# A change to a kernel

A Trainium2 kernel in raw Bass. Each change is traced through the code before it is run; then its result is given, and at the end why.

## The inputs

From the reference program:

~~~python
D_MODEL = 1024
BATCH = 1
SEQ = 128
DEPTH = 2
DEC_BATCH = 1
DEC_SEQ = 256
PAST_LEN = 128
GRID_W = 64
HEAD_DIM = 64
DIFF_HEADS = 4
GQA_HEADS = 8
GQA_KV_HEADS = 2
GQA_GROUP = GQA_HEADS // GQA_KV_HEADS
DIFF_WIDTH = DIFF_HEADS * 2 * HEAD_DIM
GQA_WIDTH = GQA_HEADS * HEAD_DIM
KV_WIDTH = GQA_KV_HEADS * HEAD_DIM
MIX_WIDTH = DIFF_WIDTH + GQA_WIDTH
IN_COLS = 3 * DIFF_WIDTH + GQA_WIDTH + 2 * KV_WIDTH
IN_SPLITS = (DIFF_WIDTH, 2 * DIFF_WIDTH, 3 * DIFF_WIDTH,
             3 * DIFF_WIDTH + GQA_WIDTH, 3 * DIFF_WIDTH + GQA_WIDTH + KV_WIDTH)
D_FF = 2816
N_EXPERTS = 8
TOP_K = 2
N_DENSE = (DEPTH + 1) // 2
N_MOE = DEPTH // 2
Q_BLOCK = 128
ROPE_THETA = 10000.0
EPS = 1e-6
DEEPNORM_ALPHA = (2 * DEPTH) ** 0.25
DEEPNORM_BETA = (8 * DEPTH) ** -0.25
kernel_name = "hybrid_diffusion_diffattn_gqa_moe_step"
~~~

The reference program's inputs, by name, type and shape:

~~~text
x_prompt: float32 [1, 128, 1024]
x_sample: float32 [1, 256, 1024]
cache_a_k: float32 [1, 2, 128, 4, 2, 64]
cache_a_v: float32 [1, 2, 128, 4, 128]
cache_b_k: float32 [1, 2, 128, 2, 64]
cache_b_v: float32 [1, 2, 128, 2, 64]
c: float32 [1, 1024]
c_ctx: float32 [1024]
w_ada: float32 [2, 1024, 6144]
b_ada: float32 [2, 6144]
w_in: float32 [2, 1024, 2304]
w_out: float32 [2, 1024, 1024]
diff_lambda: float32 [2, 4, 64]
diff_subln: float32 [2, 128]
qk_norm_gain: float32 [2, 2, 64]
ln_gain: float32 [2, 2, 1024]
ln_bias: float32 [2, 2, 1024]
w_ffn_gate: float32 [1, 1024, 2816]
w_ffn_up: float32 [1, 1024, 2816]
w_ffn_down: float32 [1, 2816, 1024]
w_router: float32 [1, 1024, 8]
w_moe_gate: float32 [1, 8, 1024, 2816]
w_moe_up: float32 [1, 8, 1024, 2816]
w_moe_down: float32 [1, 8, 2816, 1024]
~~~

## The kernel

This version passes the check below. Parts that the changes do not touch are left out, as marked.

~~~python
import math
from contextlib import ExitStack
import numpy as np
import concourse.bass as bass
from concourse import mybir
F32 = mybir.dt.float32
F32R = mybir.dt.float32r
I32 = mybir.dt.int32
ALU = mybir.AluOpType
ACT = mybir.ActivationFunctionType
AX = mybir.AxisListType.X
P = 128
D = 1024
KD = D // P
DEPTH = 2
NT = 3
HD = 64
DH, GH, GKV = 4, 8, 2
DW = DH * 2 * HD
GW = GH * HD
KVW = GKV * HD
COLS = 3 * DW + GW + 2 * KVW
AQ, AK, AV, BQ, BK, BV = 0, DW, 2 * DW, 3 * DW, 3 * DW + GW, 3 * DW + GW + KVW
F = 2816
FC = 256
# ... lines 26 to 30 left out
SCALE = HD ** -0.5
TOKENS = NT * P
CT = 32
GU_SLOTS = 3
# ... lines 35 to 41 left out
PIECE_COLS = [(0, 512), (512, 512), (1024, 512), (1536, 512), (2048, 256)]
C_ID, C_UP, C_ONES = 0, 128, 256
# ... lines 44 to 55 left out
SLOTS_PADDED = 1152
FS = 512
NSUPER = 6
# ... lines 59 to 69 left out
T_KIND, T_BASE, T_REST, T_PART, T_ROW, T_EVEN, T_ODD = [TABLE * k for k in range(7)]
ROWS_MAX = 1248
# ... lines 72 to 82 left out
def blocks_of(groups, tail, partner):
    out = [(0, P * g, 2 * g, 0) for g in range(groups)]
    if tail:
        out.append((tail, P * groups, 2 * groups, 0))
    if partner:
        out.append((partner, WIDEST, 2 * groups + (tail > 0), 1))
# ... lines 89 to 102 left out
def subs_of(steps, blocks):
    out, place = [], {}
    last = {step[0:1] + step[4:5]: k for k, step in enumerate(steps) if blocks[step[3]][0] == 0}
    for k in range(1, len(steps) + 1):
        new = []
        for kind, m, count in (("gu", k, 4), ("d", k - 1, 2)):
            if 0 < m < len(steps):
                n, at, sc, b, h = steps[m]
                if blocks[b][0] == 0 and (kind, n, h) not in place:
                    new.append(((last[n, h] + (kind == "d"), kind == "d"), kind, count, n, at, sc, h))
        for _, kind, count, n, at, sc, h in sorted(new):
# ... lines 114 to 126 left out
def part_view(parts, sub):
    kind, _, _, at, sc, h, j = sub
    if kind == "d":
        pos, r = d_granule(at, sc, 2 * h + j)
    elif sc < NSUPER - 1:
# ... lines 132 to 135 left out
def half_view(buffers, pos, r):
    at = (2 * (pos % GRANULES) + r) % HALVES
    return buffers[:, D * at:D * at + D]
def whole_view(buffers, pos):
    at = 2 * (pos % GRANULES) % HALVES
    return buffers[:, D * at:D * at + 2 * D]
def sub_view(buffers, sub):
    kind, _, _, at, sc, h, j = sub
# ... lines 144 to 160 left out
    kind = "gu" if q < (4 if sc < NSUPER - 1 else 2) else "d"
# ... lines 162 to 176 left out
def shape_constants():
# ... lines 178 to 186 left out
    n_freq = HD // 4
# ... lines 188 to 193 left out
    c[:, C_COS:C_COS + 2 * HD] = np.cos(ang).reshape(2, P, HD).transpose(1, 0, 2).reshape(P, -1)
    c[:, C_SIN:C_SIN + 2 * HD] = (np.sin(ang) * sign).reshape(2, P, HD).transpose(1, 0, 2).reshape(P, -1)
# ... lines 196 to 212 left out
ACT_PARTS = 8 + 6 + NT
def ada_expands_before(j):
    return [0, 1, 2, 3, 4, 6, 8, 9, 10, 11, 12, 12][j]
def build(nc, x_prompt, x_sample, cache_a_k, cache_a_v, cache_b_k, cache_b_v, c, c_ctx, w_ada,
          b_ada, w_in, w_out, diff_lambda, diff_subln, qk_norm_gain, ln_gain, ln_bias, w_ffn_gate,
# ... lines 218 to 220 left out
    with ctx:
        def sb(name, shape, dt=F32):
            return ctx.enter_context(nc.sbuf_tensor(name, shape, dt))
        def sb_two(name, shape):
            with nc.sbuf_tensor(name, shape, F32) as values:
                pass
            return values, sb(name + "_parts", shape, F32R)
# ... lines 228 to 235 left out
        PIECES = ["cache_a", "gate2_rows", "gu_ring", "d_ring", "scratch", "qkv"]
        PIECE_WIDTHS = [D * k for k in (1, 1, 12, 6, 9, 8)]
        ring = sb_pieces(["ring"], [HALVES * D], F32, False)[0]
        even_parts = sb_pieces([f"even_parts{g}" for g in range(17)], [2 * D] * 16 + [D], F32R, False)
        odd_parts = sb_pieces([f"odd_parts{g}" for g in range(17)], [D] + [2 * D] * 16, F32R, False)
        cache_a, gate2_rows, gu_ring, d_ring, scratch, qkv_flat = sb_pieces(PIECES, PIECE_WIDTHS, F32, False)
# ... lines 242 to 245 left out
        cache_a = cache_a[:, :].rearrange("p (a d) -> p a d", a=2)
        gate2_rows = gate2_rows[:, :].rearrange("p (a d) -> p a d", a=2)
        ring_parts = ([[a[:, 0:D], a[:, D:2 * D], a[:, :]] for a in even_parts[:16]] + [[even_parts[16][:, :], odd_parts[0][:, :]]]
                      + [[a[:, 0:D], a[:, D:2 * D], a[:, :]] for a in odd_parts[1:]])
        cst, cst_parts = sb_two("cst", [P, C_END])
        x = sb("x", [P, NT, D])
        hT, hT_parts = sb_two("hT", [P, KD, TOKENS])
        qkv = qkv_flat[:, 0:NT * COLS].rearrange("p (i d) -> p i d", i=NT)
        small = sb("small", [P, 1152])
        cache_b = small[:, 0:2 * KVW].rearrange("p (a d) -> p a d", a=2)
        o, o_parts = sb_two("o", [P, NT, D])
        gate = sb("gate", [P, 2, D])
# ... lines 258 to 272 left out
        rinv = sb("rinv", [P, 4, 2])
# ... lines 274 to 315 left out
        prob = scratch[:, 5632:7168].rearrange("p (s c k) -> p s c k", s=2, c=2)
        proj_w_hi = d_ring_parts
        out_w_hi = scratch_parts[:, 0:2048]
        proj_in_hi = scratch_parts[:, 5632:8704].rearrange("p (k t) -> p k t", k=KD)
        pT = scratch[:, 7168:8704].rearrange("p (s c k) -> p s c k", s=2, c=2)
# ... lines 321 to 329 left out
        ln_par = o_flat[:, 0:2 * D].rearrange("p (a d) -> p a d", a=2)
        mixed = o_flat[:, 2 * D:3 * D]
        early_rows = small[:, 0:D]
        hT_hi = o_parts[:, :, :].rearrange("p i d -> p (i d)")[:, 0:2 * D].rearrange("p (k t) -> p k t", k=KD)
        hidT_hi_e = cst_parts[:, C_COS:C_COS + 512].rearrange("p (s f) -> p s f", s=2)
        hidT_lo_e = [cst_parts[:, C_UP:C_UP + 256], pairs_parts[:, :, :].rearrange("p a q -> p (a q)")[:, 0:256]]
        ln_par_first = [qkv_flat[:, 6144:7168], cache_a[:, :, :].rearrange("p a d -> p (a d)")]
        ln_par_dense = [qkv_flat[:, 6144:7168], gate2_rows[:, :, :].rearrange("p a d -> p (a d)")]
        ln_par_end = [half_view(ring, 17, 0), half_view(ring, 17, 1)]
        mixed_end = hT[:, :, :].rearrange("p k t -> p (k t)")[:, 0:D]
# ... lines 340 to 342 left out
        before = small[:, 7 * NE * NE:8 * NE * NE].rearrange("p (a e) -> p a e", a=NE)
# ... lines 344 to 346 left out
        hi_slots = ([o_parts[:, 2, :], ada_rows_parts[:, :], squares_parts[:, :]]
                    + [qkv_flat_parts[:, 4096 + D * j:4096 + D * j + D] for j in range(4)])
        first_pick = o_flat[:, 0:NT * P].rearrange("p (i t) -> p i t", i=NT)
        h_rows = qkv_flat[:, 4096:4096 + NT * D].rearrange("p (i d) -> p i d", i=NT)
        y_sb = qkv_flat[:, 4096:4096 + HELD * D].rearrange("p (b d) -> p b d", b=HELD)
        late_rows = y_sb
        h_table = nc.dram_tensor("h_table", (SLOTS_PADDED, D), F32, kind="Internal").ap()
        x_kept = nc.dram_tensor("x_kept", (P, NT * D), F32, kind="Internal").ap()
        y_rows = nc.dram_tensor("y_rows", (ROWS_MAX + 4 * P, D), F32, kind="Internal").ap()
        ps = ctx.enter_context(nc.psum_tensor("ps", [P, 8, 512], F32))
        ident = cst[:, C_ID:C_ID + P]
# ... lines 358 to 361 left out
        ln_loaded = sem("ln_loaded")
        gu_landed = [sem(f"gu_landed{k}") for k in range(GU_SLOTS)]
# ... lines 364 to 394 left out
        oT_mm = sem("oT_mm")
        out_mm = sem("out_mm")
# ... lines 397 to 404 left out
        input_hi = sem("input_hi")
        input_lo = sem("input_lo")
# ... lines 407 to 454 left out
        y_stored = sem("y_stored")
        out_ready = [sem(f"out_ready{i}") for i in range(NT)]
        gu_plan = []
        def ada_piece(l, j):
            src = w_ada[l].rearrange("(p k) n -> p k n", k=KD)[:, :, 512 * j:512 * j + 512]
            gu_plan.append((("w", src, 512), (ada_mm, 12 * l + j + 1)))
        DENSE = NT * NCH
        for l in range(DEPTH):
            for j in range(4):
                ada_piece(l, j)
            for n, (c0, w) in enumerate(PIECE_COLS[m] for m in ORDER):
                src = w_in[l].rearrange("(k p) n -> p k n", p=P)[:, :, c0:c0 + w]
                gu_plan.append((("w", src, w), (qkv_mm, 15 * l + 3 * n + 3)))
# ... lines 468 to 475 stand in the diff
        n_static = len(gu_plan)
# ... lines 477 to 484 stand in the diff
        def ln_rows(e):
            return {0: ln_par_first, 1: ln_par_dense, 3: ln_par_end}.get(e, [ln_par[:, 0, :], ln_par[:, 1, :]])
        def piece_view(k, w=512):
            return gu_ring[:, gu_slot[k], 0:KD * w].rearrange("p (k n) -> p k n", k=KD)
        def chunk_view(slot):
            return gu_ring[:, slot, :].rearrange("p (k a f) -> p k a f", k=KD, a=2)
        def down_view(slot):
            return d_ring[:, slot, :].rearrange("p (f n) -> p f n", f=2)
        def gate_up_src(wg, wu, ch):
            return [w.rearrange("(k p) f -> p k f", p=P)[:, :, FC * ch:FC * ch + FC] for w in (wg, wu)]
        def down_src(wd, ch):
            return wd[FC * ch:FC * ch + FC, :].rearrange("(f p) n -> p f n", p=P)
        def proj_half(l, h):
            piece = h // 2 if h < 10 else 5 + (h - 10) // 2
            w = PIECE_COLS[ORDER[piece]][1] if piece < 5 else 512
            k = first_gu[l] + (4 + piece if piece < 5 else 17 + piece - 5)
# ... lines 501 to 506 stand in the diff
            if part == 2:
                return d_ring[:, ch % D_SLOTS, :], d_ring_parts[:, ch % D_SLOTS, :], hi
            k, c = gu_slot[dense_gu + ch], slice(2048 * part, 2048 * part + 2048)
            return gu_ring[:, k, c], gu_ring_parts[:, k, c], hi
        def piece_bank(l, j):
            return [0, 1, 7, 6][j] if l and j < 4 else 7
        def parts_at(s):
            return [3] if s == 1 else [4, 5] if s == 2 else [s + 3] if s + 3 < DENSE else []
        def expert_loop(eng, at_top, run):
            on = [eng.engine]
            name = f"experts_{eng.engine.name}"
            count = nc.alloc_registers(f"{name}_t", engines=on)
            nc.regs_mov(count, 0)
# ... lines 520 to 522 left out
            with nc.body(f"{name}_top", valid_engines=on):
                t = nc.snap(count, min_val=0, max_val=NE - 1)
                variant = eng.value_load(sched[0:1, bass.ds(t + T_KIND, 1)], min_val=0, max_val=last)
                def hint(lo, hi):
                    if lo == hi:
                        ahead.append(eng.mark_branch_hint_location())
# ... lines 529 to 550 left out
            nc.switch_bb(f"{name}_end")
        block = ctx.enter_context(nc.Block())
        @block.sync
        def _(sp):
            def load_chunk(slot, wg, wu, ch):
                for a, src in enumerate(gate_up_src(wg, wu, ch)):
                    sp.dma_start(chunk_view(slot)[:, :, a, :], src).then_inc(gu_landed[slot], 16)
            last_user = [None] * GU_SLOTS
            for k, ((kind, src, w), release) in enumerate(gu_plan):
                slot = gu_slot[k]
                if last_user[slot] is not None:
                    sp.wait_ge(*last_user[slot])
                last_user[slot] = release
                if kind == "w":
# ... lines 565 to 570 stand in the diff
                        if ch == 0:
                            sp.wait_ge(out_mm, 6)
                        if ch >= D_SLOTS:
                            sp.wait_ge(chunk_done, ch - D_SLOTS + 1)
                        sp.dma_start(down_view(ch % D_SLOTS), down_src(w_ffn_down[0], ch)).then_inc(
                            d_landed[ch % D_SLOTS], 16)
            def load_granule(experts, pos):
                kind, sc, q, _ = granule_of(pos)
                e = experts[sc % 2]
                landed = ring_landed[pos]
                if kind == "gu":
                    nk, w = (2, FS) if sc < NSUPER - 1 else (4, FC)
                    for a, src in enumerate((w_moe_gate[0, e], w_moe_up[0, e])):
                        sp.dma_start(whole_view(ring, pos).rearrange("p (k a f) -> p k a f", k=nk, a=2)[:, :, a, :],
                                     src.rearrange("(k p) f -> p k f", p=P)[:, nk * q:nk * q + nk, FS * sc:FS * sc + w]
                                     ).then_inc(landed, 16)
                else:
                    for f in range(2):
                        r0 = FS * sc + FC * q + P * f
                        sp.dma_start(half_view(ring, pos, f), w_moe_down[0, e][r0:r0 + P, :]).then_inc(landed, 16)
            def freed(t, pos):
                kind, _, _, k = granule_of(pos)
                if kind == "gu":
                    sp.wait_ge(gu_freed, t * GU_GRANULES + (k + 1))
                elif pos == GRANULES - 1:
                    sp.wait_ge(y_mm, t * HELD + HELD)
                else:
                    sp.wait_ge(d_freed, t * D_GRANULES + (k + 1))
            def experts_of(t):
                return [sp.value_load(sched[0:1, bass.ds(t + at, 1)], min_val=0, max_val=NE - 1)
                        for at in (T_EVEN, T_ODD)]
            sp.wait_ge(out_mm, 12)
            for pos in range(1, 10):
                load_granule((0, 0), pos)
            sp.wait_ge(ada_expanded, 32)
            load_granule((0, 0), 0)
            sp.wait_ge(stored, 128)
            for pos in range(10, AHEAD):
                load_granule((0, 0), pos)
            sp.wait_ge(sched_ready, 1)
            with nc.Fori(0, NE - 1, engines=[sp.engine], hint_back_edge=True) as t:
# ... lines 612 to 623 left out
            for i in range(NT):
                sp.wait_ge(out_ready[i], 1)
                dst = y_prompt[0] if i == 0 else y_sample[0][P * (i - 1):P * i, :]
                sp.dma_start(dst, x[:, i, :]).then_inc(y_stored, 16)
            sp.wait_ge(y_stored, 16 * NT)
        @block.gpsimd
        def _(pool):
# ... lines 631 to 637 left out
            def load_params(l):
                src = [(lam_in[:, :, :], diff_lambda[l].rearrange("a d -> (a d)").partition_broadcast(P)
# ... lines 640 to 643 left out
                       (cache_a[:, 0, :], cache_a_k[0, l].rearrange("t h c d -> t (h c d)")),
                       (cache_a[:, 1, :], cache_a_v[0, l].rearrange("t h d -> t (h d)")),
                       (cache_b[:, 0, :], cache_b_k[0, l].rearrange("t h d -> t (h d)")),
                       (cache_b[:, 1, :], cache_b_v[0, l].rearrange("t h d -> t (h d)"))]
                for dst, s in src:
# ... lines 649 to 660 left out
            pool.dma_start(x[:, 0, :], x_prompt[0]).then_inc(first_loaded, 16)
            pool.dma_start(x[:, 1:3, :], x_sample[0].rearrange("(i p) d -> p i d", p=P)).then_inc(first_loaded, 16)
            pool.dma_start(w_rt[:, :, :], w_router[0].rearrange("(k p) e -> p k e", p=P)).then_inc(router_loaded, 16)
            for l in range(DEPTH):
                if l == 0:
                    load_params(0)
                rstds(3, 8)
                rstds(3, 2)
                pool.wait_ge(post_done, 10 * l + 10)
                pool.wait_ge(qkv_copied, 15 * l + 15)
                pool.dma_start(new_a_k[0, l].rearrange("t h c d -> t (h c d)"), qkv[:, 0, AK:AV]).then_inc(stored, 16)
                pool.dma_start(new_a_v[0, l].rearrange("t h d -> t (h d)"), qkv[:, 0, AV:BQ]).then_inc(stored, 16)
                pool.dma_start(new_b_k[0, l].rearrange("t h d -> t (h d)"), qkv[:, 0, BK:BV]).then_inc(stored, 16)
# ... lines 674 to 679 stand in the diff
                if l == 0:
                    pool.wait_ge(ada_mm, 12)
                    pool.dma_start(bada[0:12, :], b_ada[1].rearrange("(j n) -> j n", n=512)).then_inc(bada_loaded, 16)
                    pool.wait_ge(ada_expanded, 16)
                    load_ln(0, 1)
                    load_params(1)
                    for r0 in range(0, SLOTS_PADDED, P):
                        pool.dma_start(h_table[r0:r0 + P, :].rearrange("r (c f) -> r c f", f=P),
                                       cst[:, C_ONES:C_ONES + P].unsqueeze(1).broadcast_to([P, KD, P])
                                       ).then_inc(table_cleared, 16)
                    for r0 in range(0, ROWS_MAX, P):
                        tall = min(P, ROWS_MAX - r0)
                        pool.dma_start(y_rows[r0:r0 + tall, :].rearrange("r (c f) -> r c f", f=P),
# ... lines 693 to 735 left out
        def _(act):
# ... lines 737 to 748 left out
            def split_proj_weight(l, h):
                k, value, _, hi = proj_half(l, h)
                act.wait_ge(gu_landed[gu_slot[k]], gu_value[k])
                if h == PROJ_HALVES - 1:
                    act.wait_ge(s_mm, UNITS * (l + 1))
                elif h >= 3:
# ... lines 755 to 758 left out
                elif l:
                    act.wait_ge(out_mm, 6 * l)
                act.activation(hi, value, ACT.Copy).then_inc(weight_hi, 1)
            def split_ffn_weight(q):
                ch, part = divmod(q, 3)
                value, _, hi = ffn_part(q)
                if part < 2:
                    k = dense_gu + ch
                    act.wait_ge(gu_landed[gu_slot[k]], gu_value[k])
# ... lines 768 to 779 left out
            def modulate_tile(l, i):
                cd = min(i, 1)
                s, hi = (0, proj_in_hi) if l else (1, ffn_in_hi)
                act.wait_ge(x_turned, NT * l + i + 1)
                act.wait_ge(ada_exp_copied, 20 if l else 12)
                for kc in range(KD):
                    src = ps[:, 2 * i + kc // 4, P * (kc % 4):P * (kc % 4) + P]
                    ins = act.activation(hT[:, kc, P * i:P * i + P], src, ACT.Identity, bias=mod[:, 2 * s, kc, cd:cd + 1],
# ... lines 788 to 790 left out
                act.activation(hi[:, :, P * i:P * i + P], hT[:, :, P * i:P * i + P], ACT.Copy).then_inc(input_hi, 1)
            def modulate(l, which):
                h = l
                hi = None if which else proj_in_hi
                for kc in range(KD):
                    if kc % 2:
                        if hi is not None:
                            act.wait_ge(hT_dve, 4 * h + kc // 2 + 1)
                            act.activation(hi[:, kc, :], hT[:, kc, :], ACT.Copy).then_inc(input_hi, 1)
                        continue
# ... lines 801 to 808 left out
                    if hi is not None:
                        act.wait_ge(hT_act, 4 * h + kc // 2 + 1)
                        act.activation(hi[:, kc, :], hT[:, kc, :], ACT.Copy).then_inc(input_hi, 1)
            def copy_qkv(l, place):
                n = ORDER[place]
                c0, w = PIECE_COLS[n]
                for i in range(NT):
                    q = 15 * l + 3 * place + i
                    act.wait_ge(qkv_mm, q + 1)
                    dst, src = qkv[:, i, c0:c0 + w], ps[:, (3 * place + i) % 4, 0:w]
                    if n == 3:
                        dst = dst.rearrange("p (h g d) -> p g h d", g=GKV, d=HD)
                        src = src.rearrange("p (g h d) -> p g h d", g=GKV, d=HD)
                    act.activation(dst, src, ACT.Copy).then_inc(qkv_copied, 1)
# ... lines 823 to 833 left out
            def exps(l, v):
                u = UNITS * l + v
                i, _ = tile_of_unit(v)
                nk = P if i == 0 else 3 * P
# ... lines 838 to 840 left out
                for cc in range(2):
                    ins = act.activation(prob[:, v % 2, cc, 0:nk], ps[:, 2 * (v % 2) + cc, 0:nk], ACT.Exp,
                                         bias=nbias[:, v % 2, cc:cc + 1], scale=SCALE,
                                         accum_out=rsum[:, v % 4, cc:cc + 1])
                ins.then_inc(exp_done, 1)
            def copy_pT(l, v):
                u = UNITS * l + v
                i, pr = tile_of_unit(v)
                nk = P if i == 0 else 3 * P
# ... lines 850 to 852 left out
                cc = 1 if pr >= 4 else 0
                act.activation(pT[:, v % 2, cc, 0:nk], ps[:, 4 + cc, 0:nk], ACT.Copy).then_inc(pT_act, 1)
# ... lines 855 to 872 left out
            for l in range(DEPTH):
# ... lines 874 to 893 left out
                        split_proj_weight(l, 2 * n + 4)
                    copy_qkv(l, n)
                    copy_qt(l, gs)
                for v in range(UNITS + 1):
                    if v < UNITS:
                        exps(l, v)
                    if v < 6 and v % 3 == 2:
                        copy_ada_row(l, 4 + v // 3)
                    if v >= 9 and v % 3 == 0:
                        copy_ada_row(l, 3 + v // 3)
                    if v >= 1:
                        copy_pT(l, v - 1)
                    if v >= UNITS - 3:
# ... lines 907 to 915 stand in the diff
                    split_ffn_weight(0)
                    split_ffn_weight(1)
                    modulate_tile(0, 0)
                    modulate_tile(0, 1)
                copy_second_gate(l)
                if l:
                    modulate(l, 1)
                else:
                    silu(0, 0, FC)
                    split_ffn_weight(2)
                    for s in range(1, DENSE + 1):
                        copy_hiddenT(s - 1, s - 1, FC)
                        if s == 1:
# ... lines 929 to 949 left out
            def next_rows(t):
                base, rest, part = [act.value_load(sched[0:1, bass.ds(t + at, 1)], min_val=0, max_val=SLOTS_PADDED - w)
# ... lines 952 to 955 left out
                load_row_block(bass.ds(part, 64), 64, 64, 2)
# ... lines 957 to 969 left out
            def expert(t, ng, tail, partner):
# ... lines 971 to 977 left out
                def silu_step(k):
                    _, _, sc, b, _ = steps[k]
                    rows, f = step_shape(sc, blocks[b][0])
                    act.wait_ge(gu_mm, s0 + (k + 1))
                    act.activation(hid_e[0:rows, k % 2, 0:f], ps[0:rows, 6 + k % 2, 0:f], ACT.Silu).then_inc(
# ... lines 983 to 1012 left out
                for k in range(1 if ng else 0, len(steps) + 1):
                    if k:
                        copy_turned(k - 1)
                    if k < len(steps):
# ... lines 1017 to 1026 left out
                        elif k == 2:
# ... lines 1028 to 1043 left out
                rows = [act.value_load(sched[0:1, bass.ds(t + (T_ROW + role), 1)], min_val=0, max_val=ROWS_MAX)
# ... lines 1045 to 1047 left out
                for n, k in enumerate(sorted(ends)):
# ... lines 1049 to 1054 left out
                    elif kind == 2:
# ... lines 1056 to 1062 left out
                for b, (kind, _, _, role) in enumerate(blocks):
                    tall = {0: P, 1: 32, 2: 64}[kind]
                    row = rows[role] + (0 if role else P * b)
# ... lines 1066 to 1089 left out
        def _(dve):
            chain = [0]
            n_rstd = [0]
            def link(ins):
                chain[0] += 1
                ins.then_inc(dve_step, 1)
                dve.wait_ge(dve_step, chain[0])
            def rstd_of(width, mean_scale, src, meanwhile=lambda: None):
                dve.tensor_scalar(var_in[:, 0:width], src, mean_scale, EPS, ALU.mult, ALU.add).then_inc(var_ready, 1)
# ... lines 1099 to 1118 left out
            def input_rest(dst, value, hi):
                n_input[0] += 1
                dve.wait_ge(input_hi, n_input[0])
                dve.tensor_tensor(dst, value, hi.bitcast(F32), ALU.subtract).then_inc(input_lo, 1)
            def tile_rest(l, i):
                part = (slice(None), slice(None), slice(P * i, P * i + P))
                input_rest(hT_parts[part], hT[part], (proj_in_hi if l else ffn_in_hi)[part])
            def modulate(l, which):
                h = l
                hi = None if which else proj_in_hi
                dve.wait_ge(ada_exp_copied, 16 * l + (12 if which else 4))
                for kc in range(1, KD, 2):
# ... lines 1131 to 1136 left out
                    if hi is not None:
                        for q in ([0] if kc == 1 else [kc - 2, kc - 1]):
                            input_rest(hT_parts[:, q, :], hT[:, q, :], hi[:, q, :])
                if hi is not None:
                    input_rest(hT_parts[:, KD - 1, :], hT[:, KD - 1, :], hi[:, KD - 1, :])
            def rope(i, c0, heads):
                w = heads * HD
                v = qkv[:, i, c0:c0 + w].rearrange("p (h d) -> p h d", d=HD)
                v4 = qkv[:, i, c0:c0 + w].rearrange("p (h a s d) -> p h a s d", a=2, s=2, d=16)
                ta = rope_a[:, 0:w].rearrange("p (h d) -> p h d", d=HD)
                tb = rope_b[:, 0:w].rearrange("p (h a s d) -> p h a s d", a=2, s=2, d=16)
                cos = cst[:, C_COS + HD * (i - 1):C_COS + HD * i].unsqueeze(1).broadcast_to([P, heads, HD])
                sin = cst[:, C_SIN + HD * (i - 1):C_SIN + HD * i].rearrange("p (a s d) -> p a s d", a=2, s=2)
# ... lines 1150 to 1155 left out
                return dve.tensor_tensor(v, ta, rope_b[:, 0:w].rearrange("p (h d) -> p h d", d=HD), ALU.add)
# ... lines 1157 to 1165 left out
            def post(l, n, i):
                dve.wait_ge(qkv_copied, 15 * l + 3 * ORDER.index(n) + i + 1)
                c0 = {0: AQ, 1: AK, 3: BQ, 4: BK}[n]
                heads = {0: 8, 1: 8, 3: GH, 4: GKV}[n]
                ins = None
                if n >= 3:
                    v = qkv[:, i, c0:c0 + heads * HD].rearrange("p (h d) -> p h d", d=HD)
                    ins = head_norm(v, heads, HD, qk_gain[:, n - 3, :], 1.0)
                    if i:
                        link(ins)
                if i:
                    ins = rope(i, c0, heads)
# ... lines 1178 to 1189 left out
            def row_max(l, v):
                u = UNITS * l + v
                i, _ = tile_of_unit(v)
                nk = P if i == 0 else 3 * P
                dve.wait_ge(s_mm, u + 1)
                b = 2 * (v % 2)
                link(dve.tensor_reduce(smax[:, v % 2, :], ps[:, b:b + 2, 0:nk], AX, ALU.max))
                dve.tensor_scalar(nbias[:, v % 2, :], smax[:, v % 2, :], -SCALE, None, ALU.mult).then_inc(max_done, 1)
            def combine(l, v):
                u = UNITS * l + v
                i, pr = tile_of_unit(v)
                nk = P if i == 0 else 3 * P
                dve.wait_ge(exp_done, u + 1)
                ins = dve.reciprocal(rinv[:, v % 4, :], rsum[:, v % 4, :])
                if pr < 4:
                    link(ins)
                    link(dve.scalar_tensor_tensor(out=rlam[:, :], in0=rinv[:, v % 4, 1:2],
                                                  scalar=rsum[:, v % 4, 0:1], in1=neg_lam[:, :],
                                                  op0=ALU.mult, op1=ALU.mult))
# ... lines 1209 to 1214 stand in the diff
                i, pr = tile_of_unit(v)
                nk = P if i == 0 else 3 * P
                if pr >= 4:
                    dve.wait_ge(pT_mm, u + 1)
                    dve.tensor_copy(pT[:, v % 2, 0, 0:nk], ps[:, 4, 0:nk]).then_inc(pT_dve, 1)
            def copy_o(l, v):
                u = UNITS * l + v
                i, pr = tile_of_unit(v)
                dve.wait_ge(o_mm, u + 1)
                if pr < 4:
# ... lines 1225 to 1235 stand in the diff
                if v < 3 or step > 3:
                    return
                v3 = o[:, i, 0:DW].rearrange("p (h d) -> p h d", d=2 * HD)
                sq = squares[:, 0:DW].rearrange("p (h d) -> p h d", d=2 * HD)
                if step == 0:
                    dve.wait_ge(o_copied, UNITS * l + v + 1)
                    link(dve.tensor_tensor(sq, v3, v3, ALU.mult))
                elif step == 1:
                    link(dve.tensor_reduce(var_in[:, 0:DH], sq, AX, ALU.add))
                    dve.tensor_scalar(var_in[:, 0:DH], var_in[:, 0:DH], 1.0 / (2 * HD), EPS, ALU.mult,
                                      ALU.add).then_inc(var_ready, 1)
                elif step == 2:
                    n_rstd[0] += 1
                    dve.wait_ge(rstd_ready, n_rstd[0])
                    link(dve.tensor_tensor(v3, v3, rstd[:, 0:DH].unsqueeze(2).broadcast_to([P, DH, 2 * HD]),
                                           ALU.mult))
                else:
                    lam_init = 0.8 - 0.6 * math.exp(-0.3 * l)
                    link(dve.scalar_tensor_tensor(out=v3, in0=v3, scalar=1.0 - lam_init,
                                                  in1=subln[:, :].unsqueeze(1).broadcast_to([P, DH, 2 * HD]),
# ... lines 1256 to 1294 left out
            for l in range(DEPTH):
# ... lines 1296 to 1325 left out
                    if 2 <= v < UNITS + 2:
                        copy_pT(l, v - 2)
                    if v >= 3:
                        copy_o(l, v - 3)
                    q, r = divmod(v, 3)
                    if 3 <= v < UNITS + 3:
                        norm_part(l, v - 3)
                    if q < 2 and r == 2:
                        copy_expansion(l, EXPAND_OF[4 + q][0])
                    if 1 <= q <= 8 and r == 0:
                        for k in EXPAND_OF[3 + q][-1:]:
                            copy_expansion(l, k)
                    if v >= UNITS - 1:
                        weight_rest(*proj_half(l, 10 + v - (UNITS - 1))[1:])
# ... lines 1340 to 1347 stand in the diff
                residual(l, 0, lambda i: ps[:, 2 * i:2 * i + 2, :],
                         lambda i: dve.wait_ge(out_mm, 6 * l + 2 * i + 2),
                         lambda i: tile_rest(0, 0) if l == 0 and i == 1 else None,
                         lambda i: tile_rest(0, 1) if l == 0 and i == 2 else None)
                if l:
                    modulate(l, 1)
                else:
                    ffn_mul(0, 0, FC)
                    weight_rest(*ffn_part(2))
                    for s in range(1, DENSE + 1):
                        if s:
                            dve.wait_ge(hidT_copied, s)
                            b = (s - 1) % 2
                            dve.tensor_tensor(hidT_lo[:, b, :, :],
# ... lines 1362 to 1534 left out
            def expert(t, ng, tail, partner):
# ... lines 1536 to 1566 left out
                if subs:
                    dve.wait_ge(hT_hi_ready, t + 1)
                    dve.wait_ge(gu_mm, s0 + 1)
                    dve.tensor_tensor(hT_parts[:, :, 0:P * ng], hT[:, :, 0:P * ng], hT_hi[:, :, 0:P * ng].bitcast(F32),
# ... lines 1571 to 1577 left out
                for k, (_, _, sc, b, _) in enumerate(steps):
                    rows, f = step_shape(sc, blocks[b][0])
                    if k == 0 and ng:
                        continue
# ... lines 1582 to 1588 left out
                    dve.tensor_tensor(hid_e[0:rows, k % 2, 0:f], hid_e[0:rows, k % 2, 0:f],
                                      ps[0:rows, 6 + k % 2, f:2 * f], ALU.mult).then_inc(
# ... lines 1591 to 1610 left out
                for n, k in enumerate(sorted(ends)):
# ... lines 1612 to 1617 left out
                    elif kind == 2:
# ... lines 1619 to 1669 left out
        def _(pe):
            def ada_rows(l, j, k, chunks=range(KD)):
                a = 12 * l + j
                if chunks[0] == 0:
                    pe.wait_ge(gu_landed[gu_slot[k]], gu_value[k])
                    if l and j < 2:
                        pe.wait_ge(var_ready, 13)
                    elif l and j < 4:
                        pe.wait_ge(hidT_rest, DENSE)
                    elif a:
                        pe.wait_ge(ada_row_copied, a)
                        pe.wait_ge(ada_exp_copied, 16 * l + ada_expands_before(j))
                w = piece_view(k)
# ... lines 1683 to 1709 left out
            def turn_x_tile(l, i):
# ... lines 1711 to 1713 left out
                for kc in range(KD):
                    ins = pe.transpose(ps[:, 2 * i + kc // 4, P * (kc % 4):P * (kc % 4) + P], x[:, i, P * kc:P * kc + P], ident)
                ins.then_inc(x_turned, 1)
            def turn_x(l, which):
# ... lines 1718 to 1721 left out
                for kc in range(KD):
                    if kc >= 2:
                        pe.wait_ge(hT_dve if kc % 2 else hT_act, 4 * h + kc // 2)
                    for i in range(NT):
                        ins = pe.transpose(ps[:, 4 + kc % 2, P * i:P * i + P], x[:, i, P * kc:P * kc + P], ident)
# ... lines 1727 to 1746 left out
            def project_half(l, h, banks, before, done):
# ... lines 1748 to 1752 left out
                for i in range(NT):
                    before(i)
                    for q in range(4):
                        kc = 4 * (h % 2) + q
                        t = slice(P * i, P * i + P)
                        ins = split_products(ps[:, banks[i], 0:w], proj_in_hi[:, kc, t], hT_parts[:, kc, t], hi[:, q, :],
# ... lines 1759 to 1761 left out
                    elif i == NT - 1:
                        ins.then_inc(proj_half_used, 1)
            def project(l, n):
                def bank_free(i):
# ... lines 1766 to 1768 left out
                    if l and n == 0:
                        pe.wait_ge(input_lo, ACT_PARTS + i + 1)
# ... lines 1771 to 1773 left out
            def turn_qk(l, gs):
                for g in gs:
# ... lines 1776 to 1778 left out
                    elif n in (0, 1):
# ... lines 1780 to 1782 left out
                    for m in range(1 if n in (4, "cb") else 4):
                        src = {0: qkv[:, i, AQ + P * m:AQ + P * m + P], 1: qkv[:, i, AK + P * m:AK + P * m + P],
                               3: qkv[:, i, BQ + P * m:BQ + P * m + P],
                               4: qkv[:, i, BK:BK + P], "ca": cache_a[:, 0, P * m:P * m + P],
                               "cb": cache_b[:, 0, :]}[n]
                        ins = pe.transpose(ps[:, 4 + g % 4, P * m:P * m + P], src, ident)
                    ins.then_inc(qt_mm, 1)
            def scores(l, v):
                u = UNITS * l + v
                i, pr = tile_of_unit(v)
                k0, nk = (0, P) if i == 0 else (P, 3 * P)
                if v >= 2:
                    pe.wait_ge(exp_done, u - 1)
                for cc in range(2):
                    ins = pe.matmul(ps[:, 2 * (v % 2) + cc, 0:nk], qT[HD * cc:HD * cc + HD, pr, P * i:P * i + P],
                                    kT[HD * cc:HD * cc + HD, min(pr, 4), k0:k0 + nk], start=True, stop=True)
                ins.then_inc(s_mm, 1)
            def turn_p(l, v):
                u = UNITS * l + v
                i, pr = tile_of_unit(v)
                pe.wait_ge(soft_done, u + 1)
                pe.wait_ge(pT_act, u)
                if gqa_before(u):
                    pe.wait_ge(pT_dve, gqa_before(u))
                for cc in range(1 if pr < 4 else 2):
                    for kb in range(1 if i == 0 else 3):
                        ins = pe.transpose(ps[:, 4 + cc, P * kb:P * kb + P],
                                           prob[:, v % 2, cc, P * kb:P * kb + P], ident)
                ins.then_inc(pT_mm, 1)
            def weigh_v(l, v):
                u = UNITS * l + v
                i, pr = tile_of_unit(v)
                pe.wait_ge(pT_act, u + 1)
                if pr >= 4:
# ... lines 1817 to 1833 stand in the diff
                ch, i = divmod(s, NT)
                _, lo, hi = ffn_part(3 * ch + half)
                lo = lo.rearrange("p (k n) -> p k n", k=4)
                hi = hi.rearrange("p (k n) -> p k n", k=4)
                t = slice(P * i, P * i + P)
                for q in range(4):
                    kc = 4 * half + q
                    ins = split_products(ps[:, 6 + s % 2, :], ffn_in_hi[:, kc, t], hT_parts[:, kc, t], hi[:, q, :],
                                         lo[:, q, :], kc == 0, kc == KD - 1)
                if half:
                    ins.then_inc(gu_mm, 1)
            def turn_hidden(s, k):
                pe.wait_ge(hid_ready, s + 1)
                for f in range(2):
                    ins = pe.transpose(ps[:, 6 + k % 2, P * f:P * f + P], hid[:, k % 2, P * f:P * f + P], ident)
# ... lines 1849 to 1861 left out
            for l in range(DEPTH):
                k0 = first_gu[l]
                if l == 0:
# ... lines 1865 to 1869 left out
                    pe.wait_ge(input_lo, 8)
# ... lines 1871 to 1880 left out
                for v in range(UNITS + 2):
                    q, r = divmod(v, 3)
                    if v + 1 < UNITS:
                        scores(l, v + 1)
                    if q < 2 and r == 1:
                        ada_rows(l, 4 + q, k0 + 9 + q)
                    if 2 <= q < 8 and r:
                        ada_rows(l, 4 + q, k0 + 9 + q, range(4 * (r - 1), 4 * r))
                    if 1 <= v <= UNITS:
                        turn_p(l, v - 1)
                    if v >= 2:
                        weigh_v(l, v - 2)
                    if q < 2 and r == 2:
                        ada_expand(l, EXPAND_OF[4 + q][0])
                    if q and r == 0:
                        for k in EXPAND_OF[3 + q][-1:]:
# ... lines 1897 to 1907 stand in the diff
                    t = slice(P * i, P * i + P)
                    for n in range(2):
                        for kc in range(KD):
                            _, _, lo, hi = proj_half(l, 10 + 2 * n + kc // 4)
                            c = slice(512 * (kc % 4), 512 * (kc % 4) + 512)
                            ins = split_products(ps[:, 2 * i + n, :], proj_in_hi[:, kc, t], hT_parts[:, kc, t], hi[:, c],
                                                 lo[:, c], kc == 0, kc == KD - 1)
                        ins.then_inc(out_mm, 1)
                    if l == 0 and i:
                        turn_x_tile(0, i - 1)
                if l:
                    for k in range(12, 16):
                        ada_expand(l, k)
# ... lines 1921 to 1923 left out
                if l == 0:
                    for s in range(DENSE + 1):
                        ch, i = divmod(s, NT)
                        if s < DENSE:
# ... lines 1928 to 1931 left out
                            if s < NT:
                                pe.wait_ge(input_lo, 14 + s + 1)
# ... lines 1934 to 1954 left out
                        if s:
# ... lines 1956 to 1961 left out
                            elif pc == NCH - 1:
# ... lines 1963 to 1968 left out
            def turn_back(k):
                i, hf = divmod(k, 2)
                for m in range(4):
                    ins = pe.transpose(ps[:, 1 + k, P * m:P * m + P], hT[:, 4 * hf + m, P * i:P * i + P], ident)
# ... lines 1973 to 1988 left out
            def turn_rows(i, banks):
                for kc in range(KD):
                    ins = pe.transpose(ps[:, banks[kc // 4], P * (kc % 4):P * (kc % 4) + P], x[:, i, P * kc:P * kc + P], ident)
# ... lines 1992 to 2000 left out
            def expert(t, ng, tail, partner):
# ... lines 2002 to 2012 left out
                def used(ins, i):
# ... lines 2014 to 2020 left out
                def gate_up_in_parts(k, half):
                    n, _, sc, b, h = steps[k]
                    col = blocks[b][1]
                    nk = 2 if sc < NSUPER - 1 else 4
                    bank = ps[:, 6 + k % 2, :].rearrange("p (a f) -> p a f", a=2)
                    for kc in range(4 * half, 4 * half + 4):
# ... lines 2027 to 2030 left out
                        t_hi, t_lo = hT_hi[:, kc, col:col + P], hT_parts[:, kc, col:col + P]
                        pe.matmul(bank, t_hi, w_hi, start=(kc == 0), stop=False)
                        ins = pe.matmul(bank, t_lo, w_hi, start=False, stop=False)
                        if kc % 2 and last_in_parts(k):
                            used(ins, i)
                        ins = pe.matmul(bank, t_hi, w_lo, start=False, stop=(kc == KD - 1))
                        if ends_super(k) and kc % nk == nk - 1 and kc < KD - 1:
# ... lines 2038 to 2040 left out
                def down_in_parts(k):
# ... lines 2042 to 2045 left out
                    for j in range(2):
# ... lines 2047 to 2050 left out
                        for c in range(2):
# ... lines 2052 to 2058 left out
                            if c and last_in_parts(k):
                                used(ins, i)
# ... lines 2061 to 2065 left out
                    elif k == max(ends):
# ... lines 2067 to 2079 left out
                def gate_up_of(k, half):
# ... lines 2081 to 2083 left out
                    nk = 2 if sc < NSUPER - 1 else 4
# ... lines 2085 to 2087 left out
                    for kc in range(4 * half, 4 * half + 4):
                        pos, r = gu_granule(at, sc, kc)
                        landed(pos)
                        wt = half_view(ring, pos, 2 * r // nk).rearrange("p (k a f) -> p k a f", k=nk // 2, a=2)[:, r % (nk // 2), :, :]
# ... lines 2092 to 2096 left out
                        elif kind == 2:
# ... lines 2098 to 2111 left out
                        if last_user and r == nk - 1 and not sp_:
# ... lines 2113 to 2115 left out
                def turn_of(k):
# ... lines 2117 to 2119 left out
                    for q in range(f // P):
                        ins = pe.transpose(ps[:, 6 + k % 2, P * q:P * q + P], hid_e[:, k % 2, P * q:P * q + P], ident)
                    ins.then_inc(hidT_mm, counted_to(k))
                def down_of(k):
# ... lines 2124 to 2129 left out
                    for f in fs:
# ... lines 2131 to 2140 left out
                        elif kind == 2:
# ... lines 2142 to 2162 left out
                    elif k in ends and not partner and not in_parts:
# ... lines 2164 to 2175 left out
                for k in range(len(steps) + 1):
# ... lines 2177 to 2182 left out
                    if k == 0:
                        seen.update(gu_granule(0, 0, kc)[0] for kc in range(KD))
                        continue
                    if k in in_parts:
                        gate_up_in_parts(k, 0)
                    elif k < len(steps):
# ... lines 2189 to 2193 left out
                    elif k < len(steps):
# ... lines 2195 to 2256 left out
_INS = ["x_prompt", "x_sample", "cache_a_k", "cache_a_v", "cache_b_k", "cache_b_v", "c", "c_ctx", "w_ada",
        "b_ada", "w_in", "w_out", "diff_lambda", "diff_subln", "qk_norm_gain", "ln_gain", "ln_bias",
# ... lines 2259 to 2261 left out
def kernel(**inputs):
# ... lines 2263 to 2269 left out
    for name, a in arrays.items():
        args.append(nc.dram_tensor(name, a.shape, mybir.dt.from_np(a.dtype), kind="ExternalInput").ap())
    for i, shape in enumerate(_OUTS):
        args.append(nc.dram_tensor(f"out_{i}", shape, F32, kind="ExternalOutput").ap())
# ... lines 2274 to 2276 left out
~~~

## The check

Each version is built for the chip and then run in the instruction-level simulator with its race detector on. The run must end, and the outputs must be finite and agree with the reference within bounds. A version can fail by a data race, a semaphore race, a deadlock, NaN or inf, wrong values, a read of memory that it has not written, or a refusal by the build. The simulator fills memory that was never written with NaN and refuses most reads of bytes that still belong to an earlier tile.

## Change 1, to the kernel above

~~~diff
--- before.py
+++ after.py
@@ -468,8 +468,7 @@
             for j in range(4, 12):
                 ada_piece(l, j)
             for n in range(2):
-                src = w_out[l].rearrange("(k p) n -> p k n", p=P)[:, :, 512 * n:512 * n + 512]
-                gu_plan.append((("w", src, 512), (out_mm, 6 * l + 6)))
+                gu_plan.append((("o", w_out[l][:, 512 * n:512 * n + 512], 512), (out_mm, 6 * l + 6)))
             if l == 0:
                 for ch in range(NCH):
                     gu_plan.append((("f", ch, 0), (gu_mm, NT * ch + NT)))
@@ -477,8 +476,8 @@
         gu_slot = [(k - n_static + 2) % GU_SLOTS for k in range(n_static)]
         gu_value, used = [], [0] * GU_SLOTS
         for k in range(n_static):
-            used[gu_slot[k]] += 1
-            gu_value.append(32 * used[gu_slot[k]])
+            used[gu_slot[k]] += 48 if gu_plan[k][0][0] == "o" else 32
+            gu_value.append(used[gu_slot[k]])
         gu_static = list(used)
         first_gu = {0: 0, 1: 19 + NCH}
         dense_gu = 19
@@ -501,6 +500,9 @@
             c0 = 4 * w * (h % 2)
             hi = out_w_hi if h == PROJ_HALVES - 1 else proj_w_hi[:, h % 3, 0:4 * w]
             return k, gu_ring[:, gu_slot[k], c0:c0 + 4 * w], gu_ring_parts[:, gu_slot[k], c0:c0 + 4 * w], hi
+        def turned_o(i, hf):
+            rows = o[:, i, DW:D] if hf else ps[:, 2 * i, :]
+            return rows.rearrange("p (k t) -> p k t", k=4)
         def ffn_part(q):
             ch, part = divmod(q, 3)
             hi = ffn_w_hi[ch % 2][:, 2048 * part:2048 * part + 2048]
@@ -565,6 +567,14 @@
                     for a in range(2):
                         sp.dma_start(piece_view(k, w)[:, 4 * a:4 * a + 4, :],
                                      src[:, 4 * a:4 * a + 4, :]).then_inc(gu_landed[slot], 16)
+                elif kind == "o":
+                    sp.dma_start(piece_view(k, w)[:, 0:4, :],
+                                 src[0:DW, :].rearrange("(k p) n -> p k n", p=P)).then_inc(gu_landed[slot], 16)
+                    for cc in range(2):
+                        r0 = DW + cc * (GW // 2)
+                        sp.dma_start(piece_view(k, w)[HD * cc:HD * cc + HD, 4:8, :],
+                                     src[r0:r0 + GW // 2, :].rearrange("(m d) n -> d m n", d=HD)).then_inc(
+                                         gu_landed[slot], 16)
                 else:
                     load_chunk(slot, w_ffn_gate[0], w_ffn_up[0], src)
                     for ch in ([] if src == 0 else [src - 1] if src < NCH - 1 else [src - 1, src]):
@@ -674,6 +684,9 @@
                 pool.dma_start(new_b_v[0, l].rearrange("t h d -> t (h d)"), qkv[:, 0, BV:COLS]).then_inc(stored, 16)
                 rstds(3, 4)
                 pool.wait_ge(oT_mm, 6 * l + 6)
+                if l:
+                    pool.wait_ge(input_hi, ACT_PARTS + NT + 6)
+                    pool.wait_ge(input_lo, ACT_PARTS + NT + 6)
                 load_ln(l, 0)
                 rstds(3, 1)
                 pool.wait_ge(x_ready, 6 * l + 3)
@@ -907,9 +920,8 @@
                         split_proj_weight(l, 10 + v - (UNITS - 3))
                 for i in range(NT):
                     for hf in range(2):
-                        act.wait_ge(oT_mm, 6 * l + 2 * i + hf + 1)
-                        act.activation(proj_in_hi[:, 4 * hf:4 * hf + 4, P * i:P * i + P],
-                                       ps[:, 2 * i + hf, :].rearrange("p (k t) -> p k t", k=4),
+                        act.wait_ge(oT_mm, 6 * l + 2 * i + 2)
+                        act.activation(proj_in_hi[:, 4 * hf:4 * hf + 4, P * i:P * i + P], turned_o(i, hf),
                                        ACT.Copy).then_inc(input_hi, 1)
                 if l == 0:
                     act.wait_ge(stored, 64)
@@ -1209,6 +1221,11 @@
                     p1, p0 = prob[:, v % 2, 1, 0:nk], prob[:, v % 2, 0, 0:nk]
                     ins = dve.scalar_tensor_tensor(out=p0, in0=p1, scalar=rlam[:, 0:1], in1=p0,
                                                    op0=ALU.mult, op1=ALU.add)
+                else:
+                    link(ins)
+                    for cc in range(2):
+                        ins = dve.tensor_scalar(prob[:, v % 2, cc, 0:nk], prob[:, v % 2, cc, 0:nk], rinv[:, v % 4, cc:cc + 1],
+                                                None, ALU.mult)
                 ins.then_inc(soft_done, 1)
             def copy_pT(l, v):
                 u = UNITS * l + v
@@ -1225,11 +1242,7 @@
                     dve.tensor_scalar(o[:, i, P * pr:P * pr + P], ps[:, 6, 0:P], rinv[:, v % 4, 0:1], None,
                                       ALU.mult).then_inc(o_copied, 1)
                 else:
-                    for cc in range(2):
-                        hq = pr - 4 + 4 * cc
-                        ins = dve.tensor_scalar(o[:, i, DW + HD * hq:DW + HD * hq + HD],
-                                                ps[:, 6, HD * cc:HD * cc + HD],
-                                                rinv[:, v % 4, cc:cc + 1], None, ALU.mult)
+                    ins = dve.tensor_copy(o[:, i, DW + P * (pr - 4):DW + P * (pr - 4) + P], ps[:, 6, 0:P])
                     ins.then_inc(o_copied, 1)
             def norm_part(l, v):
                 i, step = divmod(v - 3, 8)
@@ -1340,8 +1353,7 @@
                 for i in range(NT):
                     for hf in range(2):
                         part = (slice(None), slice(4 * hf, 4 * hf + 4), slice(P * i, P * i + P))
-                        input_rest(hT_parts[part], ps[:, 2 * i + hf, :].rearrange("p (k t) -> p k t", k=4),
-                                   proj_in_hi[part])
+                        input_rest(hT_parts[part], turned_o(i, hf), proj_in_hi[part])
                 if l == 0:
                     weight_rest(*ffn_part(0))
                     weight_rest(*ffn_part(1))
@@ -1817,17 +1829,19 @@
                     pe.wait_ge(pT_dve, gqa_before(u) + 1)
                 pe.wait_ge(o_copied, u)
                 nb = 1 if i == 0 else 3
-                for cc in range(1 if pr < 4 else 2):
-                    for kb in range(nb):
-                        if pr < 4:
-                            c0, w = P * pr, P
-                            rhs = (cache_a[:, 1, c0:c0 + w] if kb == 2 else
-                                   qkv[:, 0 if i == 0 else kb + 1, AV + c0:AV + c0 + w])
-                        else:
-                            c0, w = HD * cc, HD
-                            rhs = (cache_b[:, 1, c0:c0 + w] if kb == 2 else
-                                   qkv[:, 0 if i == 0 else kb + 1, BV + c0:BV + c0 + w])
-                        ins = pe.matmul(ps[:, 6, w * cc:w * cc + w], pT[:, v % 2, cc, P * kb:P * kb + P], rhs,
+                for kb in range(nb):
+                    if pr < 4:
+                        c0 = P * pr
+                        rhs = (cache_a[:, 1, c0:c0 + P] if kb == 2 else
+                               qkv[:, 0 if i == 0 else kb + 1, AV + c0:AV + c0 + P])
+                        ins = pe.matmul(ps[:, 6, 0:P], pT[:, v % 2, 0, P * kb:P * kb + P], rhs,
+                                        start=(kb == 0), stop=(kb == nb - 1))
+                        continue
+                    for cc in range(2):
+                        c0 = HD * cc
+                        values = (cache_b[:, 1, c0:c0 + HD] if kb == 2 else
+                                  qkv[:, 0 if i == 0 else kb + 1, BV + c0:BV + c0 + HD])
+                        ins = pe.matmul(ps[c0:c0 + HD, 6, 0:P], values, pT[:, v % 2, cc, P * kb:P * kb + P],
                                         start=(kb == 0), stop=(kb == nb - 1))
                 ins.then_inc(o_mm, 1)
             def gate_up(s, half):
@@ -1897,11 +1911,9 @@
                             ada_expand(l, k)
                 pe.wait_ge(o_copied, UNITS * (l + 1))
                 for i in range(NT):
-                    for hf in range(2):
-                        for m in range(4):
-                            ins = pe.transpose(ps[:, 2 * i + hf, P * m:P * m + P],
-                                               o[:, i, P * (4 * hf + m):P * (4 * hf + m) + P], ident)
-                        ins.then_inc(oT_mm, 1)
+                    for m in range(4):
+                        ins = pe.transpose(ps[:, 2 * i, P * m:P * m + P], o[:, i, P * m:P * m + P], ident)
+                    ins.then_inc(oT_mm, 2)
                 pe.wait_ge(input_lo, (ACT_PARTS + NT if l else 8) + 6)
                 pe.wait_ge(weight_lo, WEIGHT_PARTS * l + PROJ_HALVES)
                 for i in range(NT):
~~~

### Trace

1. Hunks in order.
 - Plan: the two `w_out` pieces per layer become kind "o", with source `w_out[l][:, 512*n:...]`.
 - Counts: `used` now holds semaphore units, 48 for "o" and 32 otherwise; this feeds `gu_value` and `gu_static`.
 - `turned_o(i, hf)`: bank 2i for hf 0, `o[:, i, DW:D]` for hf 1.
 - SP: three DMAs per "o" piece into `gu_ring`.
 - Pool: two waits before `load_ln(1, 0)`.
 - ACT and DVE: the out-projection input comes from `turned_o`.
 - `combine`: GQA probabilities are scaled in `prob`.
 - `copy_o`: one copy of bank 6 into `o`.
 - `weigh_v`: the GQA output is transposed, on partitions 64cc to 64cc+63 of bank 6.
 - PE: four transposes per tile, `oT_mm` by 2.

2. Do the weight rows match the new layout of `o`? Unit pr writes `o[:, i, DW + P*(pr-4) : ...+P]`, so k = 4+m with m = pr-4. Partition 64cc+d holds element d of head m+4cc, as the removed line `hq = pr - 4 + 4 * cc` has it. The old feature was therefore DW + 64(m+4cc) + d. The load takes `r0 = DW + cc * (GW // 2)`, GW//2 = 256, and "(m d) n -> d m n" puts row DW+256cc+64m+d at partition 64cc+d, chunk 4+m. These are equal. Examples: pr 4, cc 0 gives row 512+d; pr 5, cc 1 gives 512+256+64+d; pr 7, cc 1 gives 960+d, ending at 1023. Chunks 0 to 3 take rows 0 to 511 in the old form. The SBUF side keeps partitions in dim 0, so the DMA rule about later dims is met.

3. Can the landing count be met too early? An "o" piece issues 16 + 2*16 = 48, and `used[...] += 48`. An "f" chunk issues two DMAs through `load_chunk`, 32; a "w" piece issues two, 32. Each slot waits for `last_user` before reloading, so the increments of two pieces do not mix, and `gu_value` is the full cumulative count that the Trainium skill's DMA page demands. `gu_static` changed unit, and no printed line uses it; its readers, if any, are left out.

4. `weigh_v` for GQA: lhsT is `values` [128 keys, 64], rhs is pT [128 keys, 128 queries], out is [64, 128] on `ps[c0:c0+HD, 6, 0:P]`. Shapes agree. Start partitions are 0 and 64, both legal column tile positions, and K = 128 for both, so no two row tiles meet in a bank.

5. The groups interleave: for nb = 3 the order is (kb0,cc0,start), (kb0,cc1,start), (kb1,cc0), and so on. Does the second start erase the first group's bits? The Trainium skill's PSUM page says that the clearing covers the bank times the written 32-partition quadrants, and that groups in different quadrants are independent. cc 0 uses quadrants 0 and 1, cc 1 uses 2 and 3. kb1 and kb2 therefore accumulate. For i = 0, nb = 1, each is a single start and stop. The next diff unit starts over all four quadrants once `o_copied` reaches u.

6. Normalisation: queries now lie along the free axis of the output, so a per-partition rinv would be wrong there. It moved to `prob`, where the partition is the query. `link(ins)` makes the reciprocal complete before either `tensor_scalar` reads `rinv[:, v % 4, cc:cc + 1]`. Both cc are scaled; the second carries `soft_done`. The removed `copy_o` had the same shape, two DVE writes with an increment on the last; the VectorE queue is strict FIFO by the skill, and the second instruction ends last. `turn_p` waits `soft_done` u+1 before reading `prob`. For v = 4, slot 0 is scaled, transposed, then reused by v = 6. The wait before that `exps` is in lines 838-840, left out. It has to guard PE's reads of `prob` by `turn_p`, which themselves follow the scaling through `soft_done`, so such a wait also orders the new DVE write.

7. Two-step `o` reads. PE waits `o_copied >= UNITS*(l+1)`, then transposes tile i into bank 2i and adds 2. ACT waits `6*l + 2*i + 2`: for l = 0 the values are 2, 4, 6, and for l = 1 they are 8, 10, 12. Each wait covers the DVE copies of the GQA half through PE. DVE then reads `turned_o` after `input_hi`. The norm touches only `o[:, i, 0:DW]`, with its last step at v = 22 before the last copy at v = 23, so PE's wait covers it. Can PE strike bank 2i while it is read? The out products wait for `input_lo` +6, all six parts. Banks 1, 3 and 5 now hold no transposes of `o` and are merely overwritten by start products after that wait.

8. Who overwrites `o` while ACT and DVE still read it? Formerly only PE read it and `oT_mm` was enough. For l = 1, `ln_rows(2)` is `ln_par` = `o_flat[:, 0:2D]`, tiles 0 and 1, a genuine new hazard. The pool waits are ACT_PARTS + NT + 6 = 17+3+6 = 26. Counting DVE's `input_lo`: `modulate(0,0)` gives 1+2+2+2+1 = 8, the out inputs 6, FFN tiles 3, layer 1 tiles 3, out inputs 6: total 26. ACT's `input_hi` counts the same parts. The hazard closes at those two waits.

9. For l = 0, `ln_par_first` lies in `qkv_flat` 6144:7168 and in `cache_a`, not in `o`; attention is finished by `oT_mm` 6. `mixed` is `o_flat[:, 2D:3D]`, tile 2. DVE writes it in `residual`, whose `out_mm` wait follows PE's `input_lo` wait, hence after both readers.

10. Does `split_ffn_weight(0)` on ACT, right after the loop, land in `o` while DVE still reads it? The address of `ffn_w_hi` is left out. The preceding `act.wait_ge(stored, 64)` guards the stores that read `qkv`, and `ln_par_first` begins at 6144 = 3*2048, exactly past one chunk of hi parts. Both point at `qkv`, not `o`. `modulate_tile` waits for `x_turned`, after the residual.

11. Can the new pool waits deadlock? Reaching 26 needs ACT, DVE and PE's transposes only; the four `rstds` of the attention norm are issued before them in `rstds(3, 4)`. The LN load is needed only in the later residual. No cycle.

12. Legality: DVE reads fp32 from PSUM and SBUF; the input subtraction has both SBUF inputs starting at partition 0. `then_inc(oT_mm, 2)` is an increment above 1 on a compute instruction; `then_inc(hidT_mm, counted_to(k))` shows that the builder takes a computed amount. `turned_o` is defined in `build`'s scope before both users.

13. Weighing: no fault follows from the printed lines. The riskiest new access is ACT's and DVE's read of `o[:, i, DW:D]` against the layer 1 LN load, closed by `pool.wait_ge(input_lo, ACT_PARTS + NT + 6)` and its `input_hi` twin. Next is the interleaved accumulation in bank 6, closed by disjoint quadrants. What remains uncertain is any left-out use of `gu_static` and the unseen place of `ffn_w_hi`. The forecast is a pass.

Verdict before the run: it passes the check (chance of passing: 86 in 100).

### Result

The version passed the check. It also gave the right result on a Trainium2 chip.

## Why change 1 passed

A near version failed with a data race:

~~~text
RaceCondition: Single-core race (core 0)
WRITE(o) without proper synchronization with prior op READ(o) which is Activation instruction #442, but this WRITE is only synchronized with Activation instructions through #439. The current op is SDMA packets on SWDGE queue 0 (qPoolDynamic) engines 0,1,2,3,4,5,6,7,8,9,10,11,12,13,14,15 (#53 on engine 0).
Prior Instruction I-2007 : ACT Activation wait:S[oT_mm]>=8 out=[dt.float32r@scratch_parts_set+7168:[[9216, 128], [384, 4], [1, 128]]] in=[dt.float32@o_set+512:[[3072, 128], [1, 512]], 0, 1, 0] func=ActivationFunctionType.Copy  update:S[input_hi]++1
[cut]
~~~

From that version to this one:

~~~diff
--- before.py
+++ after.py
@@ -685,4 +685,7 @@
                 rstds(3, 4)
                 pool.wait_ge(oT_mm, 6 * l + 6)
+                if l:
+                    pool.wait_ge(input_hi, ACT_PARTS + NT + 6)
+                    pool.wait_ge(input_lo, ACT_PARTS + NT + 6)
                 load_ln(l, 0)
                 rstds(3, 1)
~~~

The change moves the GQA half of `o` from transposed PSUM banks to direct reads: `turned_o(i, 1)` returns `o[:, i, DW:D]` to ACT and DVE. Before, PE transposed both halves, so `oT_mm` covered the projection's reads of `o`.

In layer 1, `load_ln(l, 0)` most likely writes `ln_par`, which is `o_flat[:, 0:2 * D]`, tiles 0 and 1. `oT_mm` at 12 now shows only that PE has finished.

The near version kept that wait alone. Its message names a `qPoolDynamic` DMA writing `o` against ACT instruction #442, a Copy from `o_set+512` with `oT_mm` at least 8. That is the `hf` 1 read of tile 0 in layer 1. The write was ordered only with ACT through #439. The DMA is likely the LN load; the message does not name its source line.

The added waits require 17 + 3 + 6 = 26 on `input_hi` and `input_lo`, the counts after all six parts of layer 1. They cover the ACT and DVE readers respectively; the DVE race on its own was not run. The rule comes from the code and the message: a DMA write must wait for every compute reader's completion.

The interleaved groups in bank 6 hold too. The PSUM page makes groups in different quadrants independent, and `ps[c0:c0 + HD, 6, 0:P]` uses disjoint quadrants.

The trace in hindsight. The forecast was right. Step 8 decided it: it found the new readers of `o`, counted 26 and closed the hazard with the two pool waits.

Step 11 is false in "the four `rstds` of the attention norm": `norm_part` raises `n_rstd` once for each of three tiles, so there are three, each of width `DH` = 4. Its "needs ACT, DVE and PE's transposes only" is also too narrow: before its copies ACT runs `split_proj_weight`, which waits for `gu_landed`, so SP's weight loads are needed too.

Steps 8 and 9 rested on the left-out bodies of `load_ln` and `residual`, step 6 on an unseen wait before `exps`, and step 10 on a guess about `ffn_w_hi`. The pass settles the simulator doubts over `gu_static`, `ffn_w_hi` and deadlock for this build. The chip run shows only that its result was right.

To carry over. When a consumer begins to read a buffer directly instead of another engine's copy of it, find the next write to every alias of that buffer and check that it is ordered after the new readers' completion, not only after the old reader's.
